# A change to a kernel

A Trainium2 kernel in Tile. Each change is traced through the code before it is run; then its result is given, and at the end why.

## The inputs

From the reference program:

~~~python
D_MODEL = 2048
BATCH = 1
SEQ = 256
DEPTH = 1
RET_HEADS = 4
RET_QK_DIM = 64
RET_V_DIM = 128
RET_WIDTH = RET_HEADS * RET_V_DIM
RET_CHUNK = 128
RET_COLS = 2 * RET_HEADS * RET_QK_DIM + 2 * RET_WIDTH
RWKV_HEADS = 8
RWKV_HEAD_DIM = 64
RWKV_WIDTH = RWKV_HEADS * RWKV_HEAD_DIM
RWKV_DECAY_RANK = 96
RWKV_A_RANK = 96
RWKV_GATE_RANK = 256
RWKV_GN_EPS = 64e-5
RWKV_COLS = 3 * RWKV_WIDTH + RWKV_DECAY_RANK + RWKV_A_RANK + RWKV_GATE_RANK
MOBA_HEADS = 8
MOBA_HEAD_DIM = 128
MOBA_WIDTH = MOBA_HEADS * MOBA_HEAD_DIM
MOBA_BLOCK = 256
MOBA_TOPK = 3
MOBA_Q_CHUNK = 32
MOBA_COLS = 3 * MOBA_WIDTH
NEG_INF = -1e30
MIX_WIDTH = RET_WIDTH + RWKV_WIDTH + MOBA_WIDTH
IN_COLS = RET_COLS + RWKV_COLS + MOBA_COLS
D_FF = 5632
CONV_WIDTH = 3
NORM_EPS = 1e-6
kernel_name = "hybrid_retention_rwkv7_moba_convffn_trunk"
_drawn_inputs = setup_inputs
def setup_inputs(seed: int = 0) -> dict:
    key = jax.random.key(seed)
    ks = jax.random.split(key, 24)
    D, L = D_MODEL, DEPTH
    f32 = jnp.float32
    def nrm(k, shape, scale):
        return jax.random.normal(k, shape, f32) * scale
    ratio = (jnp.arange(RWKV_WIDTH, dtype=f32) / (RWKV_WIDTH - 1)) ** 0.85
    return {
        "x": nrm(ks[0], (BATCH, SEQ, D), 1.0),
        "c": nrm(ks[1], (BATCH, D), 1.0),
        "w_in": nrm(ks[2], (L, D, IN_COLS), D ** -0.5),
        "w_out": nrm(ks[3], (L, MIX_WIDTH, D), MIX_WIDTH ** -0.5),
        "rwkv_mu": jax.random.uniform(ks[4], (L, RWKV_COLS), f32),
        "rwkv_w0": (-6.5 + 5.0 * ratio)[None, :] + nrm(ks[5], (L, RWKV_WIDTH), 0.1),
        "rwkv_w_up": nrm(ks[6], (L, RWKV_DECAY_RANK, RWKV_WIDTH), 0.1 * RWKV_DECAY_RANK ** -0.5),
        "rwkv_a0": nrm(ks[7], (L, RWKV_WIDTH), 0.1),
        "rwkv_a_up": nrm(ks[8], (L, RWKV_A_RANK, RWKV_WIDTH), RWKV_A_RANK ** -0.5),
        "rwkv_g_up": nrm(ks[9], (L, RWKV_GATE_RANK, RWKV_WIDTH), RWKV_GATE_RANK ** -0.5),
        "rwkv_k_k": 0.85 + nrm(ks[10], (L, RWKV_WIDTH), 0.05),
        "rwkv_k_a": 1.0 + nrm(ks[11], (L, RWKV_WIDTH), 0.05),
        "rwkv_r_k": -0.04 + nrm(ks[12], (L, RWKV_HEADS, RWKV_HEAD_DIM), 0.1),
        "rwkv_ln_w": 1.0 + nrm(ks[13], (L, RWKV_WIDTH), 0.05),
        "rwkv_ln_b": nrm(ks[14], (L, RWKV_WIDTH), 0.02),
        "w_ffn_up": nrm(ks[15], (L, D, 2 * D_FF), D ** -0.5),
        "ffn_conv_w": nrm(ks[16], (L, CONV_WIDTH, 2 * D_FF), CONV_WIDTH ** -0.5),
        "ffn_conv_b": nrm(ks[17], (L, 2 * D_FF), 0.02),
        "w_ffn_down": nrm(ks[18], (L, D_FF, D), D_FF ** -0.5),
        "w_ada": nrm(ks[19], (L, D, 6 * D), 0.5 * D ** -0.5),
        "b_ada": nrm(ks[20], (L, 6 * D), 0.02),
        "norm_mix": 1.0 + nrm(ks[21], (L, D), 0.05),
        "norm_ffn": 1.0 + nrm(ks[22], (L, D), 0.05),
        "norm_final": 1.0 + nrm(ks[23], (D,), 0.05),
    }
def setup_inputs(seed=0):
    import zlib
    import numpy as np
    out = dict(_drawn_inputs(seed))
    spreads = {}
    factors = {'rwkv_w_up': 64.0,
     'rwkv_a0': 8.0,
     'rwkv_k_k': 200.0,
     'rwkv_k_a': 8.0,
     'rwkv_ln_w': 64.0,
     'rwkv_ln_b': 200.0,
     'ffn_conv_b': 27.508,
     'norm_mix': 3.893,
     'norm_ffn': 10.114}
    for name, (base, spread) in spreads.items():
        noise = np.random.default_rng([zlib.crc32(name.encode()), seed]).standard_normal(out[name].shape)
        drawn = base * np.exp(spread * noise) if base else spread * noise
        out[name] = __import__('jax').numpy.asarray(drawn.astype(out[name].dtype))
    for name, factor in factors.items():
        out[name] = (out[name] * factor).astype(out[name].dtype)
    return out
~~~

## The kernel

This version passes the check below. Parts that the changes do not touch are left out, as marked.

~~~python
import math
import numpy as np
import concourse.bass as bass
import concourse.tile as tile
from concourse import mybir
F32 = mybir.dt.float32
F32R = mybir.dt.float32r
I32 = mybir.dt.int32
AF = mybir.ActivationFunctionType
OP = mybir.AluOpType
AX = mybir.AxisListType
T = 256
D = 2048
NF = 16
DFF = 5632
NP = DFF // 128
EPS = 1e-6
GN_EPS = 64e-5
KG = 4
R_ORDER = [12, 13, 14, 15, 4, 5, 6, 7, 0, 1, 2, 3, 8, 9, 10, 11] + list(range(16, 28))
OUT_A = [0, 1, 2, 3, 8, 9, 10, 11]
OUT_B = [12, 13, 14, 15, 4, 5, 6, 7]
def weight_order():
    order = {}
    w = []
    for kg in range(NF // KG):
        for t in R_ORDER:
            w += [(t, kg * KG + j) for j in range(KG)]
    for t in range(28, 52):
        w += [(t, k) for k in range(NF)]
    order["in"] = w
    order["out"] = [(t, k) for ks in (OUT_A, OUT_B) for t in range(NF) for k in ks]
    w = []
    for i in range(NP):
        w += [(i, k) for k in range(NF)] + [(NP + i, k) for k in range(NF)]
    order["up"] = w
    order["down"] = [(t, k) for t in range(NF) for k in range(NP)]
    return order
ORDER = weight_order()
VEC = {}
# ... lines 41 to 46 left out
NVEC = _n
CST = {}
# ... lines 49 to 53 left out
NCST = _n
def constants():
# ... lines 56 to 58 left out
    def put(name, a):
        o, w = CST[name]
        c[:, o:o + w] = a
    put("ident", p == i)
    put("blk", p // 64 == i // 64)
    same = p // 32 == i // 32
# ... lines 65 to 73 left out
    dec = np.zeros((128, 4, 384))
    j = np.arange(128)[:, None]
    t = np.arange(256)[None, :]
    for h in range(4):
        lg = math.log1p(-(2.0 ** (-5 - h)))
        d = np.where(t >= j, np.exp(lg * np.maximum(t - j, 0)), 0.0) * 64 ** -0.5
        dec[:, h, :256] = d
        dec[:, h, 256:] = d[:, :128]
    return c.astype(np.float32), dec.reshape(128, -1).astype(np.float32)
RAWB, CONVB, AHEAD = 3, 3, 2
def trunk(tc, A, dump=None):
    nc = tc.nc
    V, S, PE, G = nc.vector, nc.scalar, nc.tensor, nc.gpsimd
    from contextlib import ExitStack
    ctx = ExitStack()
    def pool(name, bufs, **kw):
        return ctx.enter_context(tc.tile_pool(name=name, bufs=bufs, **kw))
    const = pool("const", 1)
    arena = pool("arena", 31)
    stream = pool("stream", 1)
    small = pool("small", 1)
    mid = ctx.enter_context(ExitStack())
    mixer = mid.enter_context(tc.tile_pool(name="mixer", bufs=1))
    psum = pool("psum", 1, space=bass.MemoryType.PSUM)
    ctx.enter_context(tc.manual_schedule())
    count = [0]
    def nm(s):
        count[0] += 1
        return f"{s}{count[0]}"
    def s4(name, dt=F32):
        return arena.tile([128, 4, T], dt, tag="s4", name=nm(name))
    def s2(name, dt=F32):
        return mixer.tile([128, 512], dt, tag="s2", name=nm(name), bufs=6)
    def s1(name, dt=F32):
        return small.tile([128, T], dt, tag="s1", name=nm(name), bufs=8)
    def tiny(name, w, dt=F32, bufs=4):
        return small.tile([128, w], dt, tag=f"t{w}", name=nm(name), bufs=bufs)
    alive = [0]
    def done(n=1):
        alive[0] -= n
    def bank(name="bg"):
        alive[0] += 1
        return psum.tile([128, 512], F32, tag="bg", name=nm(name), bufs=5)
    def flat(ap):
        return ap.rearrange("p a b -> p (a b)")
    def rsqrt(x, w):
        y = tiny("rsy", w)
        a = tiny("rsa", w)
        yi = y.bitcast(I32)
        V.tensor_scalar(yi, x.bitcast(I32), 1, None, op0=OP.logical_shift_right)
        V.tensor_scalar(yi, yi, -1.0, float(0x5F3759DF), op0=OP.mult, op1=OP.add)
        for _ in range(3):
            V.scalar_tensor_tensor(a, y, -0.5, y, op0=OP.mult, op1=OP.mult)
            V.tensor_tensor(a, a, x, op=OP.mult)
            V.scalar_tensor_tensor(y, a, 1.5, y, op0=OP.add, op1=OP.mult)
        return y
    cst = const.tile([128, NCST], F32, name="cst")
    vec = const.tile([128, NVEC], F32, name="vec")
    S.dma_start(vec, A["vec"])
    S.dma_start(cst, A["cst"])
    def K(name, a=0, b=None):
        o, w = CST[name]
        return cst[:, o + a:o + (w if b is None else b)]
    def vv(name, i=0, n=1):
        o, _ = VEC[name]
        return vec[:, o + i:o + i + n]
    ident = K("ident")
    XT = [s4("x") for _ in range(4)]
    for g in range(4):
        nc.sync.dma_start(XT[g], A["xT"][:, 4 * g:4 * g + 4, :])
    stream_items = []
    ada = lambda s, g: [("ada", s, g, q) for q in range(4)]
    wb = {m: len(ORDER[m]) // 16 for m in ORDER}
    def mix(a, b):
        out = []
        n = max(len(a), 1)
        j = 0
        for i, x in enumerate(a):
            out.append(x)
            want = (i + 1) * len(b) // n
            out += b[j:want]
            j = want
        return out + b[j:]
    pairs = lambda g: ada(1, g) + ada(0, g)
    stream_items += pairs(0)
    rb = [("w", "in", b) for b in range(wb["in"])]
    late = []
    for s in (2, 4, 3):
        for g in range(4):
            late += ada(s, g)
    for kg in range(4):
        blocks = rb[7 * kg:7 * kg + 7]
        if kg < 3:
            stream_items += mix(blocks[:5], pairs(kg + 1)) + blocks[5:]
        else:
            stream_items += mix(blocks, late[:8])
    rest = rb[28:] + [("w", "out", b) for b in range(wb["out"])]
    stream_items += mix(rest[:-4], late[8:]) + rest[-4:]
    up = [("w", "up", b) for b in range(wb["up"])]
    stream_items += mix(up, [x for g in range(4) for x in ada(5, g)])
    stream_items += [("w", "down", b) for b in range(wb["down"])]
# ... lines 175 to 177 left out
    def pump():
        while loaded[0] < len(stream_items) and loaded[0] < consumed[0] + RAWB:
            it = stream_items[loaded[0]]
            r = stream.tile([128, 2048], F32, tag="raw", name=nm("raw"), bufs=RAWB)
            if it[0] == "w":
                nc.sync.dma_start(r, A["w_" + it[1]][it[2]])
            else:
                _, s, g, q = it
                nc.sync.dma_start(r, A["w_ada"][(s * 4 + g) * 4 + q])
            raws.append(r)
            loaded[0] += 1
    pump()
    silu_c = const.tile([128, 16], F32, name="silu_c")
    S.activation(silu_c, vv("c", 0, 16), AF.Silu)
    ms = bank("ms")
    for g in range(4):
        sq = s4("sq")
        S.activation(sq, XT[g], AF.Square)
        for j in range(4):
            for h in range(2):
                PE.matmul(ms[:, h:h + 1], sq[:, j, 128 * h:128 * h + 128], K("mean"), start=(g + j + h == 0),
                          stop=(g == 3 and j == 3), skip_group_check=True)
    def norm_bcast(ms, name):
        m = tiny("m", 2)
        V.tensor_scalar(m, ms[:, 0:2], EPS, None, op0=OP.add)
        r = rsqrt(m, 2)
        out = bank(name)
        for h in range(2):
            PE.matmul(out[:, 128 * h:128 * h + 128], r[:, h:h + 1].to_broadcast([128, 128]), ident,
                      start=True, stop=True)
        return out
    rs = norm_bcast(ms, "rs1")
    for g in range(4):
        V.tensor_tensor(XT[g], XT[g], rs[:, None, 0:T].to_broadcast([128, 4, T]), op=OP.mult)
    done(2)
    mod = {s: const.tile([128, 16], F32, name=f"mod{s}") for s in range(6)}
    accs = {}
    def ada_block(s, g, q, raw):
        if q == 0:
            accs[s, g] = stream.tile([128, 512], F32, tag="acc", name=nm("acc"), bufs=2)
        acc = accs[s, g]
        for j in range(4):
            k = 4 * q + j
            src = raw[:, 512 * j:512 * j + 512]
            if k == 0:
                V.tensor_scalar(acc, src, silu_c[:, 0:1], None, op0=OP.mult)
            else:
                V.scalar_tensor_tensor(acc, src, silu_c[:, k:k + 1], acc, op0=OP.mult, op1=OP.add)
    H = {}
    def ada_done(s, g):
        acc = accs.pop((s, g))
        ps = bank("ada")
        for j in range(4):
            PE.matmul(ps[:, j:j + 1], acc[:, 128 * j:128 * j + 128], K("one"), start=True, stop=True)
        m = mod[s][:, 4 * g:4 * g + 4]
        V.tensor_tensor(m, ps[:, 0:4], vv("b_ada", 16 * s + 4 * g, 4), op=OP.add)
        done()
        if s in (1, 4):
            V.scalar_tensor_tensor(m, m, 1.0, vv("norm_mix" if s == 1 else "norm_ffn", 4 * g, 4),
                                   op0=OP.add, op1=OP.mult)
        if s == 0:
            h_group(g, XT[g], mod[1], mod[0])
    def split(x, name):
        hi, lo = s4(name + "hi", F32R), s4(name + "lo", F32R)
        S.copy(hi, x)
        V.tensor_tensor(lo, x, hi.bitcast(F32), op=OP.subtract)
        return hi, lo
    def h_group(g, xn, gain, shift):
        for j in range(4):
            f = 4 * g + j
            V.tensor_scalar(xn[:, j], xn[:, j], gain[:, f:f + 1], shift[:, f:f + 1], op0=OP.mult, op1=OP.add)
        H[g] = split(xn, "h")
    chunks = []
    hooks = {}
    pos = [0]
    part = [0]
    def convert_until(c):
        while len(chunks) <= c and pos[0] < len(stream_items):
            it = stream_items[pos[0]]
            raw = raws[pos[0]]
            if it[0] == "ada":
                _, s, g, q = it
                ada_block(s, g, q, raw)
                if q == 3:
                    hooks.setdefault(len(chunks), []).append(lambda s=s, g=g: ada_done(s, g))
            else:
                half = part[0]
                hi = stream.tile([128, 8, 128], F32R, tag="hi", name=nm("hi"), bufs=CONVB)
                lo = stream.tile([128, 8, 128], F32R, tag="lo", name=nm("lo"), bufs=CONVB)
# ... lines 267 to 276 left out
    proj = {}
    tasks = []
    def group_tile(t):
        g = t // 4
        if g not in proj:
            proj[g] = s4(f"proj{g}_")
        return proj[g][:, t % 4]
    moba_tiles = {}
    def evac_in(t, k, ps):
        if t < 28:
            dst = group_tile(t)
            if k == KG - 1:
                S.copy(dst, ps)
            else:
                V.tensor_tensor(dst, ps, dst, op=OP.add)
            if k == NF - 1:
                if t == R_ORDER[15]:
                    tasks.append((rwkv(), 0))
                if t == R_ORDER[-1]:
                    tasks.append((retention(), 0))
        else:
            m = t - 28
            x = s1("mb")
            S.copy(x, ps)
            moba_tiles[m] = x
            if m % 3 == 2:
                tasks.append((moba(m // 3), 2))
    MIX = {}
    def retention():
        q2k2, vg, gg = proj[4], proj[5], proj[6]
        dec = [arena.tile([128, 2, 384], F32, tag="s4", name=nm("dec")) for _ in range(2)]
        for i in range(2):
            G.dma_start(dec[i], A["dec"][:, 768 * i:768 * i + 768].rearrange("p (a b) -> p a b", a=2))
        S.activation(gg, gg, AF.Silu)
        mixed = MIX[0] = s4("mix_ret")
        ss = const.tile([128, 8], F32, name="ret_ss")
        O = s4("ret_o")
        Ov = O.rearrange("p a b -> p (a b)").rearrange("p (a b) -> p a b", a=8)
        yield 2
        for h in range(4):
            pb = slice(64 * (h % 2), 64 * (h % 2) + 64)
            q, k = q2k2[pb, h // 2], q2k2[pb, 2 + h // 2]
            sc = bank("ret_s")
            PE.matmul(sc[:, 0:256], k[:, 0:128], q, start=True, stop=True)
            PE.matmul(sc[:, 256:384], k[:, 128:256], q[:, 128:256], start=True, stop=True)
            vt = bank("ret_v")
            for j in range(2):
                PE.transpose(vt[:, 128 * j:128 * j + 128], vg[:, h, 128 * j:128 * j + 128], ident)
            yield
            sm = s2("ret_sm")
            V.tensor_tensor(sm[:, 0:384], sc[:, 0:384], dec[h // 2][:, h % 2], op=OP.mult)
            vs = s1("ret_vs")
            S.copy(vs, vt[:, 0:256])
            done(2)
            yield 1
            o = bank("ret_o")
            PE.matmul(o[:, 0:128], sm[:, 0:128], vs[:, 0:128], start=True, stop=True)
            PE.matmul(o[:, 128:256], sm[:, 128:256], vs[:, 0:128], start=True, stop=False)
            PE.matmul(o[:, 128:256], sm[:, 256:384], vs[:, 128:256], start=False, stop=True)
            yield
            junk = s1("ret_j")
            for j in range(2):
                S.activation(junk[:, 128 * j:128 * j + 128], o[:, 128 * j:128 * j + 128], AF.Square,
                             scale=128 ** -0.5, accum_out=ss[:, 2 * h + j:2 * h + j + 1])
            S.copy(Ov[:, 2 * h:2 * h + 2], o[:, 0:256].rearrange("p (a b) -> p a b", a=2))
            done()
            yield 2 * (h < 3)
        m = tiny("rm", 8)
        V.tensor_scalar(m, ss, EPS, None, op0=OP.add)
        r = rsqrt(m, 8)
        V.tensor_tensor(Ov, Ov, r[:, :, None].to_broadcast([128, 8, 128]), op=OP.mult)
        yield 1
        for hh in range(2):
            ot = bank("ret_ot")
            for j in range(4):
                PE.transpose(ot[:, 128 * j:128 * j + 128], Ov[:, 4 * hh + j], ident)
            yield
            V.tensor_tensor(mixed[:, 2 * hh:2 * hh + 2], ot.rearrange("p (a b) -> p a b", a=2),
                            gg[:, 2 * hh:2 * hh + 2], op=OP.mult)
            done()
            yield 1 - hh
    def moba(h):
        q, k, v = (moba_tiles.pop(3 * h + i) for i in range(3))
        slope = 2.0 ** (-(h + 1)) * math.sqrt(128.0)
        scale = 128.0 ** -0.5
        g = 2 + h // 4
        if g not in MIX:
            MIX[g] = s4("mix_moba")
        sc = bank("mo_s")
        PE.matmul(sc[:, 0:256], q[:, 128:256], k, start=True, stop=True)
        PE.matmul(sc[:, 256:384], q[:, 0:128], k[:, 0:128], start=True, stop=True)
        vt = bank("mo_v")
        for j in range(2):
            PE.transpose(vt[:, 128 * j:128 * j + 128], v[:, 128 * j:128 * j + 128], ident)
        yield
        p = s2("mo_p")
        V.scalar_tensor_tensor(p[:, 0:256], K("ndist"), slope, sc[:, 0:256], op0=OP.mult, op1=OP.add)
        V.scalar_tensor_tensor(p[:, 256:384], K("ndist", 128), slope, sc[:, 256:384], op0=OP.mult, op1=OP.add)
        mx = tiny("mx", 2)
        V.tensor_reduce(mx[:, 0:1], p[:, 0:256], axis=AX.X, op=OP.max)
        V.tensor_reduce(mx[:, 1:2], p[:, 256:384], axis=AX.X, op=OP.max)
        V.tensor_scalar(mx, mx, -scale, None, op0=OP.mult)
        vs = s1("mo_vs")
        S.copy(vs, vt[:, 0:256])
        rs = tiny("rs", 2)
        S.activation(p[:, 0:256], p[:, 0:256], AF.Exp, bias=mx[:, 0:1], scale=scale, accum_out=rs[:, 0:1])
        S.activation(p[:, 256:384], p[:, 256:384], AF.Exp, bias=mx[:, 1:2], scale=scale, accum_out=rs[:, 1:2])
        done(2)
        yield
        ri = tiny("ri", 2)
        V.reciprocal(ri, rs)
        V.tensor_scalar(p[:, 0:256], p[:, 0:256], ri[:, 0:1], None, op0=OP.mult)
        V.tensor_scalar(p[:, 256:384], p[:, 256:384], ri[:, 1:2], None, op0=OP.mult)
        yield 1
        pt = bank("mo_pt")
        PE.transpose(pt[:, 0:128], p[:, 256:384], ident)
        PE.transpose(pt[:, 128:256], p[:, 0:128], ident)
        PE.transpose(pt[:, 256:384], p[:, 128:256], ident)
        yield
        ptb = s2("mo_ptb")
        S.copy(ptb[:, 0:384], pt[:, 0:384])
        done()
        yield 1
        o = bank("mo_o")
        PE.matmul(o[:, 0:256], vs[:, 0:128], ptb[:, 0:256], start=True, stop=True)
        PE.matmul(o[:, 128:256], vs[:, 128:256], ptb[:, 256:384], start=False, stop=True, skip_group_check=True)
        yield
        S.copy(MIX[g][:, h % 4], o[:, 0:256])
        done()
    def rwkv():
        omu = const.tile([128, 16], F32, name="omu")
        V.tensor_scalar(omu, vv("mu", 0, 16), -1.0, 1.0, op0=OP.mult, op1=OP.add)
        oka = const.tile([128, 4], F32, name="oka")
        V.tensor_scalar(oka, vv("k_a", 0, 4), -1.0, 1.0, op0=OP.mult, op1=OP.add)
        wua = arena.tile([128, 2, 512], F32, tag="s4", name="wua")
        G.dma_start(wua, A["wua"])
        gup = arena.tile([128, 2, 512], F32, tag="s4", name="gup")
        G.dma_start(gup, A["g_up"])
        def shift(grp):
            x = proj[grp]
            m = s4("rwm")
            for j in range(4):
                t = 4 * grp + j
# ... lines 420 to 459 left out
        gate = s4("gate")
# ... lines 461 to 480 left out
        rnx = arena.tile([128, 2, 8, 64], F32, tag="s4", name="rnx")
# ... lines 482 to 484 left out
        PC = const.tile([128, 4, 8], F32, name="pc")
        R = [arena.tile([128, 8, 128], F32, tag="s4", name=f"R{h}") for h in range(2)]
        vT, bT, kT = (arena.tile([128, 2, 512], F32, tag="s4", name=n) for n in ("vT", "bT", "kT"))
# ... lines 488 to 545 left out
        X = {}
        maskb = K("mask")[:, None, :].to_broadcast([128, 2, T])
        for h in range(2):
            sl = slice(128 * h, 128 * h + 128)
            for f in range(4):
                X[h, f] = arena.tile([128, 2, 512], F32, tag="s4", name=nm("xx"))
# ... lines 552 to 604 left out
        bd = [arena.tile([128, 8, 128], F32, tag="s4", name=f"bd{h}") for h in range(2)]
# ... lines 606 to 615 left out
        for h in range(2):
# ... lines 617 to 651 left out
            yield 1 - h
        if dump:
            dump("R0", R[0]); dump("R1", R[1]); dump("M1", M1)
        U = arena.tile([128, 2, 512], F32, tag="s4", name="U")
        sb = const.tile([128, 4, 128], F32, name="sb")
        pcs = const.tile([128, 4, 64], F32, name="pcs")
        V.memset(sb, 0.0)
        mixed = MIX[1] = s4("mix_rwkv")
        for h in range(2):
            y = psum.tile([128, 512], F32, tag="y", name=f"yps{h}", bufs=1)
# ... lines 662 to 735 left out
            for f in range(4):
                dst = mixed[:, f, sl]
                V.scalar_tensor_tensor(dst, yt[:, 128 * f:128 * f + 128], vv("ln_w", f), bv[:, f, sl],
                                       op0=OP.mult, op1=OP.add)
                V.scalar_tensor_tensor(dst, dst, vv("ln_b", f), gate[:, f, sl], op0=OP.add, op1=OP.mult)
            done()
            yield
    MX = {}
    x1 = []
    def run_tasks(n):
        for _ in range(n):
            for i, (t, need) in enumerate(tasks):
                if alive[0] + need <= 4:
                    break
            else:
                assert not tasks
                return
            tasks.pop(i)
            try:
                need = next(t)
                tasks.append((t, need or 0))
            except StopIteration:
                pass
    def out_start():
        while tasks:
            run_tasks(1)
        if dump:
            for g in range(4):
                dump(f"mix{g}", MIX[g])
        for g in (0, 2):
            MX[g] = split(MIX.pop(g), "mx")
        for g in range(4):
            x = s4("x1")
            G.dma_start(x, A["xT"][:, 4 * g:4 * g + 4, :])
            x1.append(x)
    def out_mid():
        for g in (3, 1):
            MX[g] = split(MIX.pop(g), "mx")
    def evac_out(t, k, ps):
        dst = x1[t // 4][:, t % 4]
        V.scalar_tensor_tensor(dst, ps, mod[2][:, t:t + 1], dst, op0=OP.mult, op1=OP.add)
        if k == OUT_B[-1]:
            norm_acc(t, dst)
    norm = {}
    def norm_acc(t, x):
        if t == 0:
            norm["ps"] = psum.tile([128, 512], F32, tag="y", name=nm("nps"), bufs=1)
        sq = s1("nsq")
        S.activation(sq, x, AF.Square)
        for h in range(2):
            PE.matmul(norm["ps"][:, h:h + 1], sq[:, 128 * h:128 * h + 128], K("mean"), start=(t + h == 0),
                      stop=(t == NF - 1), skip_group_check=True)
    def ffn_start():
        if dump:
            for g in range(4):
                dump(f"x1_{g}", x1[g])
        mid.close()
        tail.append(ctx.enter_context(tc.tile_pool(name="tail", bufs=3, reuse_waits="tile")))
        rs = norm_bcast(norm["ps"], "rs2")
        for g in range(4):
            xn = s4("xn")
            V.tensor_tensor(xn, x1[g], rs[:, None, 0:T].to_broadcast([128, 4, T]), op=OP.mult)
            h_group(g, xn, mod[4], mod[3])
        done()
    GT = {}
    uv = {}
    tail = []
    def evac_up(t, k, ps):
        u = s1("u")
        S.activation(u, ps, AF.Identity, scale=vv("cw2", t), bias=vv("cb", t))
        V.scalar_tensor_tensor(u[:, 1:], ps[:, 0:T - 1], vv("cw1", t), u[:, 1:], op0=OP.mult, op1=OP.add)
        V.scalar_tensor_tensor(u[:, 2:], ps[:, 0:T - 2], vv("cw0", t), u[:, 2:], op0=OP.mult, op1=OP.add)
        if t < NP:
            uv[t] = u
            return
        i = t - NP
        S.activation(u, u, AF.Silu)
        v = uv.pop(i)
        V.tensor_tensor(v, v, u, op=OP.mult)
        if i % 4 == 0:
            g = i // 4
            late = lambda n: tail[0].tile([128, 4, T], F32R, tag="gt", name=nm(n))
            GT[g] = (late("ghi") if g == 10 else s4("ghi", F32R), late("glo") if g >= 9 else s4("glo", F32R))
        hi, lo = GT[i // 4]
        S.copy(hi[:, i % 4], v)
        V.tensor_tensor(lo[:, i % 4], v, hi[:, i % 4].bitcast(F32), op=OP.subtract)
    def evac_down(t, k, ps):
        dst = x1[t // 4][:, t % 4]
        V.scalar_tensor_tensor(dst, ps, mod[5][:, t:t + 1], dst, op0=OP.mult, op1=OP.add)
        norm_acc(t, dst)
    def finish():
        rs = norm_bcast(norm["ps"], "rs3")
        for t in range(NF):
            dst = x1[t // 4][:, t % 4]
            V.scalar_tensor_tensor(dst, dst, vv("norm_final", t), rs[:, 0:T], op0=OP.mult, op1=OP.mult)
            if t % 4 == 3:
                nc.sync.dma_start(A["outT"][:, t - 3:t + 1, :], x1[t // 4])
    def operands(m, k):
        src = H if m in ("in", "up") else MX if m == "out" else GT
        hi, lo = src[k // 4]
        return hi[:, k % 4], lo[:, k % 4]
    evac = {"in": evac_in, "out": evac_out, "up": evac_up, "down": evac_down}
    n_chunks = sum(len(w) for w in ORDER.values()) // 8
    first_out = len(ORDER["in"]) // 8
    first_up = first_out + len(ORDER["out"]) // 8
    first_down = first_up + len(ORDER["up"]) // 8
    hooks.setdefault(first_out, []).append(out_start)
    hooks.setdefault(first_out + 16, []).append(out_mid)
    hooks.setdefault(first_up, []).append(ffn_start)
    ends = {"in": None, "out": (OUT_A[-1], OUT_B[-1]), "up": (NF - 1,), "down": (NP - 1,)}
    starts = {"in": None, "out": (OUT_A[0], OUT_B[0]), "up": (0,), "down": (0,)}
    cur = [None]
    for c in range(n_chunks):
        convert_until(c + AHEAD)
        for f in hooks.pop(c, []):
            f()
        m, base, whi, wlo = chunks[c]
        ready = []
        for j in range(8):
            t, k = ORDER[m][base + j]
            if m == "in":
                first = k % KG == 0 if t < 28 else k == 0
                last = k % KG == KG - 1 if t < 28 else k == NF - 1
            else:
                first, last = k in starts[m], k in ends[m]
            if first:
                cur[0] = psum.tile([128, T], F32, tag="mm", name=nm("mm"), bufs=2)
            ps = cur[0]
            hi, lo = operands(m, k)
            PE.matmul(ps, whi[:, j], hi, start=first, stop=False)
            PE.matmul(ps, whi[:, j], lo, start=False, stop=False)
            PE.matmul(ps, wlo[:, j], hi, start=False, stop=last)
            if last:
                ready.append((t, k, ps))
        for t, k, ps in ready:
            evac[m](t, k, ps)
        run_tasks(2 if m == "in" else 3)
    finish()
    ctx.close()
_INS = ["vec", "cst", "dec", "xT", "w_ada", "w_in", "w_out", "w_up", "w_down", "wua", "g_up"]
def layouts(inputs):
# ... lines 877 to 897 left out
    wua = np.zeros((128, 2, 512), np.float32)
    wua[0:96, 0] = f["rwkv_w_up"][0]
    wua[96, 0] = f["rwkv_w0"][0]
    wua[0:96, 1] = f["rwkv_a_up"][0]
    a["wua"] = wua
    a["g_up"] = np.ascontiguousarray(f["rwkv_g_up"][0].reshape(2, 128, 512).transpose(1, 0, 2))
    w = f["w_ada"][0].reshape(4, 4, 128, 6, 4, 512)
    a["w_ada"] = np.ascontiguousarray(w.transpose(3, 4, 0, 2, 1, 5)).reshape(96, 128, 2048)
    def cut(w, order, kt):
        n = w.shape[1] // 128
        t = w.reshape(kt, 128, n, 128)
        ks = np.array([k for _, k in order])
        ts = np.array([c for c, _ in order])
        blocks = t[ks, :, ts, :].reshape(-1, 16, 128, 128)
        return np.ascontiguousarray(blocks.transpose(0, 2, 1, 3)).reshape(-1, 128, 2048)
    wi = f["w_in"][0]
    p = np.zeros((D, 52 * 128), np.float32)
# ... lines 915 to 926 left out
def kernel(**inputs):
# ... lines 928 to 931 left out
    A = {n: nc.dram_tensor(n, arrays[n].shape, F32, kind="ExternalInput").ap() for n in _INS}
    A["outT"] = nc.dram_tensor("outT", (128, NF, T), F32, kind="ExternalOutput").ap()
# ... lines 934 to 939 left out
~~~

## The check

Each version is built for the chip and then run in the instruction-level simulator with its race detector on. The run must end, and the outputs must be finite and agree with the reference within bounds. A version can fail by a data race, a semaphore race, a deadlock, NaN or inf, wrong values, a read of memory that it has not written, or a refusal by the build. The simulator fills memory that was never written with NaN and refuses most reads of bytes that still belong to an earlier tile. Tile gives a tile its slot at its first write; tiles of one tag take their slots in the order in which the code first writes them, while other ready work may be reordered; a deadlock over slots is found when the kernel is built.

## Change 1, to the kernel above

~~~diff
--- before.py
+++ after.py
@@ -16,25 +16,39 @@
 NP = DFF // 128
 EPS = 1e-6
 GN_EPS = 64e-5
-KG = 4
 R_ORDER = [12, 13, 14, 15, 4, 5, 6, 7, 0, 1, 2, 3, 8, 9, 10, 11] + list(range(16, 28))
-OUT_A = [0, 1, 2, 3, 8, 9, 10, 11]
-OUT_B = [12, 13, 14, 15, 4, 5, 6, 7]
+M_ORDER = list(range(28, 52))
+OUT_A = [0, 1, 2, 3, 8, 9, 10, 11, 12, 13, 14, 15]
+OUT_B = [4, 5, 6, 7]
+SPLIT_UP = 21
 def weight_order():
-    order = {}
-    w = []
-    for kg in range(NF // KG):
-        for t in R_ORDER:
-            w += [(t, kg * KG + j) for j in range(KG)]
-    for t in range(28, 52):
-        w += [(t, k) for k in range(NF)]
-    order["in"] = w
-    order["out"] = [(t, k) for ks in (OUT_A, OUT_B) for t in range(NF) for k in ks]
-    w = []
-    for i in range(NP):
-        w += [(i, k) for k in range(NF)] + [(NP + i, k) for k in range(NF)]
-    order["up"] = w
-    order["down"] = [(t, k) for t in range(NF) for k in range(NP)]
+    def run(t, ks, part):
+        return [(t, k, k == ks[0], k == ks[-1], part) for k in ks]
+    order = {m: [] for m in ("in", "out", "up", "down")}
+    ks = [list(range(4 * g, 4 * g + 4)) for g in range(4)]
+    for g in range(4):
+        half = M_ORDER[12 * (g - 1):12 * g] if g in (1, 2) else []
+        for i, t in enumerate(R_ORDER):
+            order["in"] += run(t, ks[g], (0, 1, 1, 2)[g])
+            if half and i % 7 in (1, 3, 6):
+                order["in"] += run(half.pop(0), ks[0] + ks[1], 0)
+        for t in half:
+            order["in"] += run(t, ks[0] + ks[1], 0)
+    for t in M_ORDER:
+        order["in"] += run(t, ks[2] + ks[3], 2)
+    for part, k in ((0, OUT_A), (2, OUT_B)):
+        for t in range(NF):
+            order["out"] += run(t, k, part)
+    for part, k in zip((0, 1, 1), ks):
+        for i in range(SPLIT_UP):
+            order["up"] += run(i, k, part) + run(NP + i, k, part)
+    for i in range(max(SPLIT_UP, NP - SPLIT_UP)):
+        if i < SPLIT_UP:
+            order["up"] += run(i, ks[3], 2) + run(NP + i, ks[3], 2)
+        if SPLIT_UP + i < NP:
+            order["up"] += run(SPLIT_UP + i, list(range(NF)), 3) + run(NP + SPLIT_UP + i, list(range(NF)), 3)
+    for t in range(NF):
+        order["down"] += run(t, list(range(NP)), 3)
     return order
 ORDER = weight_order()
 VEC = {}
@@ -80,6 +94,7 @@
         dec[:, h, :256] = d
         dec[:, h, 256:] = d[:, :128]
     return c.astype(np.float32), dec.reshape(128, -1).astype(np.float32)
+ADA = {"mix": 0, "ffn": 32, "g1": 64, "g2": 80}
 RAWB, CONVB, AHEAD = 3, 3, 2
 def trunk(tc, A, dump=None):
     nc = tc.nc
@@ -89,13 +104,12 @@
     def pool(name, bufs, **kw):
         return ctx.enter_context(tc.tile_pool(name=name, bufs=bufs, **kw))
     const = pool("const", 1)
-    arena = pool("arena", 31)
+    arena = pool("arena", 30)
     stream = pool("stream", 1)
     small = pool("small", 1)
     mid = ctx.enter_context(ExitStack())
     mixer = mid.enter_context(tc.tile_pool(name="mixer", bufs=1))
     psum = pool("psum", 1, space=bass.MemoryType.PSUM)
-    ctx.enter_context(tc.manual_schedule())
     count = [0]
     def nm(s):
         count[0] += 1
@@ -105,7 +119,7 @@
     def s2(name, dt=F32):
         return mixer.tile([128, 512], dt, tag="s2", name=nm(name), bufs=6)
     def s1(name, dt=F32):
-        return small.tile([128, T], dt, tag="s1", name=nm(name), bufs=8)
+        return mixer.tile([128, T], dt, tag="s1", name=nm(name), bufs=8)
     def tiny(name, w, dt=F32, bufs=4):
         return small.tile([128, w], dt, tag=f"t{w}", name=nm(name), bufs=bufs)
     alive = [0]
@@ -113,7 +127,7 @@
         alive[0] -= n
     def bank(name="bg"):
         alive[0] += 1
-        return psum.tile([128, 512], F32, tag="bg", name=nm(name), bufs=5)
+        return psum.tile([128, 512], F32, tag="bg", name=nm(name), bufs=4)
     def flat(ap):
         return ap.rearrange("p a b -> p (a b)")
     def rsqrt(x, w):
@@ -141,9 +155,6 @@
     XT = [s4("x") for _ in range(4)]
     for g in range(4):
         nc.sync.dma_start(XT[g], A["xT"][:, 4 * g:4 * g + 4, :])
-    stream_items = []
-    ada = lambda s, g: [("ada", s, g, q) for q in range(4)]
-    wb = {m: len(ORDER[m]) // 16 for m in ORDER}
     def mix(a, b):
         out = []
         n = max(len(a), 1)
@@ -154,24 +165,23 @@
             out += b[j:want]
             j = want
         return out + b[j:]
-    pairs = lambda g: ada(1, g) + ada(0, g)
-    stream_items += pairs(0)
-    rb = [("w", "in", b) for b in range(wb["in"])]
-    late = []
-    for s in (2, 4, 3):
-        for g in range(4):
-            late += ada(s, g)
-    for kg in range(4):
-        blocks = rb[7 * kg:7 * kg + 7]
-        if kg < 3:
-            stream_items += mix(blocks[:5], pairs(kg + 1)) + blocks[5:]
-        else:
-            stream_items += mix(blocks, late[:8])
-    rest = rb[28:] + [("w", "out", b) for b in range(wb["out"])]
-    stream_items += mix(rest[:-4], late[8:]) + rest[-4:]
-    up = [("w", "up", b) for b in range(wb["up"])]
-    stream_items += mix(up, [x for g in range(4) for x in ada(5, g)])
-    stream_items += [("w", "down", b) for b in range(wb["down"])]
+    ada = lambda kind, *gs: [("ada", kind, g, q) for g in gs for q in range(8)]
+    blk = {m: [("w", m, b) for b in range(len(ORDER[m]) // 16)] for m in ORDER}
+    stream_items = ada("mix", 0)
+    win, out = blk["in"], blk["out"]
+    stream_items += mix(win[:6], ada("mix", 1)) + win[6:7]
+    stream_items += mix(win[7:18], ada("mix", 2)) + win[18:20]
+    stream_items += mix(win[20:31], ada("mix", 3)) + win[31:33]
+    stream_items += mix(win[33:], ada("g1", 0, 1))
+    stream_items += mix(out[:12], ada("ffn", 0)) + out[12:]
+    up = blk["up"]
+    n = 8 * SPLIT_UP
+    cut = [i * n // 16 for i in range(5)]
+    for g in range(3):
+        part = up[cut[g]:cut[g + 1]]
+        stream_items += mix(part[:-2], ada("ffn", g + 1)) + part[-2:]
+    stream_items += mix(up[cut[3]:], ada("g2", 0, 1))
+    stream_items += blk["down"]
     raws = []
     loaded = [0]
     consumed = [0]
@@ -182,21 +192,26 @@
             if it[0] == "w":
                 nc.sync.dma_start(r, A["w_" + it[1]][it[2]])
             else:
-                _, s, g, q = it
-                nc.sync.dma_start(r, A["w_ada"][(s * 4 + g) * 4 + q])
+                _, kind, g, q = it
+                nc.sync.dma_start(r, A["w_ada"][ADA[kind] + 8 * g + q])
             raws.append(r)
             loaded[0] += 1
     pump()
     silu_c = const.tile([128, 16], F32, name="silu_c")
     S.activation(silu_c, vv("c", 0, 16), AF.Silu)
-    ms = bank("ms")
+    xsq = s4("xsq")
     for g in range(4):
-        sq = s4("sq")
+        sq = xsq if g == 0 else s4("sq")
         S.activation(sq, XT[g], AF.Square)
+        if g:
+            V.tensor_tensor(xsq, xsq, sq, op=OP.add)
+    def mean_square():
+        ms = bank("ms")
         for j in range(4):
             for h in range(2):
-                PE.matmul(ms[:, h:h + 1], sq[:, j, 128 * h:128 * h + 128], K("mean"), start=(g + j + h == 0),
-                          stop=(g == 3 and j == 3), skip_group_check=True)
+                PE.matmul(ms[:, h:h + 1], xsq[:, j, 128 * h:128 * h + 128], K("mean"), start=(j + h == 0),
+                          stop=(j == 3), skip_group_check=True)
+        return ms
     def norm_bcast(ms, name):
         m = tiny("m", 2)
         V.tensor_scalar(m, ms[:, 0:2], EPS, None, op0=OP.add)
@@ -206,46 +221,65 @@
             PE.matmul(out[:, 128 * h:128 * h + 128], r[:, h:h + 1].to_broadcast([128, 128]), ident,
                       start=True, stop=True)
         return out
-    rs = norm_bcast(ms, "rs1")
-    for g in range(4):
-        V.tensor_tensor(XT[g], XT[g], rs[:, None, 0:T].to_broadcast([128, 4, T]), op=OP.mult)
-    done(2)
-    mod = {s: const.tile([128, 16], F32, name=f"mod{s}") for s in range(6)}
+    XN = {"mix": XT}
+    RS = {}
+    def norm_scale(ms, kind):
+        ps = norm_bcast(ms, "rs")
+        RS[kind] = small.tile([128, T], F32, tag="rs", name="rs_" + kind)
+        S.copy(RS[kind], ps[:, 0:T])
+        done()
+    mod = {n: const.tile([128, 16], F32, name=f"mod_{n}") for n in ("mix_gain", "mix_shift", "ffn_gain", "ffn_shift",
+                                                                    "g1", "g2")}
     accs = {}
-    def ada_block(s, g, q, raw):
+    H = {}
+    def ada_block(kind, g, q, raw):
+        if kind == "mix" and g == 0 and q == 4:
+            norm_scale(mean_square(), "mix")
+            done()
         if q == 0:
-            accs[s, g] = stream.tile([128, 512], F32, tag="acc", name=nm("acc"), bufs=2)
-        acc = accs[s, g]
-        for j in range(4):
-            k = 4 * q + j
-            src = raw[:, 512 * j:512 * j + 512]
+            accs[kind, g] = stream.tile([128, 1024], F32, tag="acc", name=nm("acc"), bufs=1)
+        acc = accs[kind, g]
+        for j in range(2):
+            k = 2 * q + j
+            src = raw[:, 1024 * j:1024 * j + 1024]
             if k == 0:
                 V.tensor_scalar(acc, src, silu_c[:, 0:1], None, op0=OP.mult)
             else:
                 V.scalar_tensor_tensor(acc, src, silu_c[:, k:k + 1], acc, op0=OP.mult, op1=OP.add)
-    H = {}
-    def ada_done(s, g):
-        acc = accs.pop((s, g))
+    def ada_done(kind, g):
+        acc = accs.pop((kind, g))
         ps = bank("ada")
-        for j in range(4):
+        for j in range(8):
             PE.matmul(ps[:, j:j + 1], acc[:, 128 * j:128 * j + 128], K("one"), start=True, stop=True)
-        m = mod[s][:, 4 * g:4 * g + 4]
-        V.tensor_tensor(m, ps[:, 0:4], vv("b_ada", 16 * s + 4 * g, 4), op=OP.add)
+        if kind in ("g1", "g2"):
+            V.tensor_tensor(mod[kind][:, 8 * g:8 * g + 8], ps[:, 0:8], vv("b_ada", 32 + 48 * (kind == "g2") + 8 * g, 8),
+                            op=OP.add)
+            done()
+            return
+        o = 0 if kind == "mix" else 48
+        sh, gn = (mod[kind + n][:, 4 * g:4 * g + 4] for n in ("_shift", "_gain"))
+        V.tensor_tensor(gn, ps[:, 4:8], vv("b_ada", o + 16 + 4 * g, 4), op=OP.add)
+        V.scalar_tensor_tensor(gn, gn, 1.0, vv("norm_" + kind, 4 * g, 4), op0=OP.add, op1=OP.mult)
+        V.tensor_tensor(sh, ps[:, 0:4], vv("b_ada", o + 4 * g, 4), op=OP.add)
         done()
-        if s in (1, 4):
-            V.scalar_tensor_tensor(m, m, 1.0, vv("norm_mix" if s == 1 else "norm_ffn", 4 * g, 4),
-                                   op0=OP.add, op1=OP.mult)
-        if s == 0:
-            h_group(g, XT[g], mod[1], mod[0])
+        if kind in XN:
+            h_group(kind, g)
     def split(x, name):
         hi, lo = s4(name + "hi", F32R), s4(name + "lo", F32R)
         S.copy(hi, x)
         V.tensor_tensor(lo, x, hi.bitcast(F32), op=OP.subtract)
         return hi, lo
-    def h_group(g, xn, gain, shift):
+    def h_group(kind, g):
+        x = XN[kind][g]
+        xn = x if kind == "mix" else s4("xn")
+        V.tensor_tensor(xn, x, RS[kind][:, None, :].to_broadcast([128, 4, T]), op=OP.mult)
         for j in range(4):
             f = 4 * g + j
-            V.tensor_scalar(xn[:, j], xn[:, j], gain[:, f:f + 1], shift[:, f:f + 1], op0=OP.mult, op1=OP.add)
+            gain, shift = (mod[kind + n][:, f:f + 1] for n in ("_gain", "_shift"))
+            if j % 2:
+                S.activation(xn[:, j], xn[:, j], AF.Identity, scale=gain, bias=shift)
+            else:
+                V.tensor_scalar(xn[:, j], xn[:, j], gain, shift, op0=OP.mult, op1=OP.add)
         H[g] = split(xn, "h")
     chunks = []
     hooks = {}
@@ -256,10 +290,10 @@
             it = stream_items[pos[0]]
             raw = raws[pos[0]]
             if it[0] == "ada":
-                _, s, g, q = it
-                ada_block(s, g, q, raw)
-                if q == 3:
-                    hooks.setdefault(len(chunks), []).append(lambda s=s, g=g: ada_done(s, g))
+                _, kind, g, q = it
+                ada_block(kind, g, q, raw)
+                if q == 7:
+                    hooks.setdefault(len(chunks), []).append(lambda kind=kind, g=g: ada_done(kind, g))
             else:
                 half = part[0]
                 hi = stream.tile([128, 8, 128], F32R, tag="hi", name=nm("hi"), bufs=CONVB)
@@ -282,30 +316,31 @@
             proj[g] = s4(f"proj{g}_")
         return proj[g][:, t % 4]
     moba_tiles = {}
-    def evac_in(t, k, ps):
+    def evac_in(t, part, ps):
         if t < 28:
             dst = group_tile(t)
-            if k == KG - 1:
-                S.copy(dst, ps)
-            else:
-                V.tensor_tensor(dst, ps, dst, op=OP.add)
-            if k == NF - 1:
-                if t == R_ORDER[15]:
-                    tasks.append((rwkv(), 0))
-                if t == R_ORDER[-1]:
-                    tasks.append((retention(), 0))
         else:
-            m = t - 28
-            x = s1("mb")
-            S.copy(x, ps)
-            moba_tiles[m] = x
-            if m % 3 == 2:
-                tasks.append((moba(m // 3), 2))
+            if part == 0:
+                moba_tiles[t] = s4("mb") if t % 4 == 0 else moba_tiles[t - t % 4]
+            dst = moba_tiles[t][:, t % 4]
+        if part == 0:
+            S.copy(dst, ps)
+        else:
+            V.tensor_tensor(dst, ps, dst, op=OP.add)
+        if part == 2:
+            if t == R_ORDER[15]:
+                tasks.append((rwkv(), 0))
+            if t == R_ORDER[-1]:
+                tasks.append((retention(), 0))
+            if t >= 28 and t % 3 == 0:
+                tasks.append((moba((t - 28) // 3), 2))
     MIX = {}
+    finished = set()
     def retention():
         q2k2, vg, gg = proj[4], proj[5], proj[6]
         dec = [arena.tile([128, 2, 384], F32, tag="s4", name=nm("dec")) for _ in range(2)]
         for i in range(2):
+            S.copy(dec[i][:, 0, 0:1], gg[:, 0, 0:1])
             G.dma_start(dec[i], A["dec"][:, 768 * i:768 * i + 768].rearrange("p (a b) -> p a b", a=2))
         S.activation(gg, gg, AF.Silu)
         mixed = MIX[0] = s4("mix_ret")
@@ -355,8 +390,9 @@
                             gg[:, 2 * hh:2 * hh + 2], op=OP.mult)
             done()
             yield 1 - hh
+        finished.add(0)
     def moba(h):
-        q, k, v = (moba_tiles.pop(3 * h + i) for i in range(3))
+        q, k, v = (moba_tiles[28 + 3 * h + i][:, (28 + 3 * h + i) % 4] for i in range(3))
         slope = 2.0 ** (-(h + 1)) * math.sqrt(128.0)
         scale = 128.0 ** -0.5
         g = 2 + h // 4
@@ -403,14 +439,18 @@
         yield
         S.copy(MIX[g][:, h % 4], o[:, 0:256])
         done()
+        if h % 4 == 3:
+            finished.add(g)
     def rwkv():
         omu = const.tile([128, 16], F32, name="omu")
         V.tensor_scalar(omu, vv("mu", 0, 16), -1.0, 1.0, op0=OP.mult, op1=OP.add)
         oka = const.tile([128, 4], F32, name="oka")
         V.tensor_scalar(oka, vv("k_a", 0, 4), -1.0, 1.0, op0=OP.mult, op1=OP.add)
         wua = arena.tile([128, 2, 512], F32, tag="s4", name="wua")
+        S.copy(wua[:, 0, 0:1], proj[3][:, 3, 0:1])
         G.dma_start(wua, A["wua"])
         gup = arena.tile([128, 2, 512], F32, tag="s4", name="gup")
+        S.copy(gup[:, 0, 0:1], proj[3][:, 3, 0:1])
         G.dma_start(gup, A["g_up"])
         def shift(grp):
             x = proj[grp]
@@ -653,8 +693,8 @@
         if dump:
             dump("R0", R[0]); dump("R1", R[1]); dump("M1", M1)
         U = arena.tile([128, 2, 512], F32, tag="s4", name="U")
-        sb = const.tile([128, 4, 128], F32, name="sb")
-        pcs = const.tile([128, 4, 64], F32, name="pcs")
+        sb = mixer.tile([128, 4, 128], F32, name="sb")
+        pcs = mixer.tile([128, 4, 64], F32, name="pcs")
         V.memset(sb, 0.0)
         mixed = MIX[1] = s4("mix_rwkv")
         for h in range(2):
@@ -740,12 +780,13 @@
                 V.scalar_tensor_tensor(dst, dst, vv("ln_b", f), gate[:, f, sl], op0=OP.add, op1=OP.mult)
             done()
             yield
+        finished.add(1)
     MX = {}
     x1 = []
     def run_tasks(n):
         for _ in range(n):
             for i, (t, need) in enumerate(tasks):
-                if alive[0] + need <= 4:
+                if alive[0] + need <= 3:
                     break
             else:
                 assert not tasks
@@ -756,31 +797,31 @@
                 tasks.append((t, need or 0))
             except StopIteration:
                 pass
+    def run_until(ready):
+        while tasks and not ready():
+            run_tasks(1)
     def out_start():
-        while tasks:
-            run_tasks(1)
-        if dump:
-            for g in range(4):
-                dump(f"mix{g}", MIX[g])
-        for g in (0, 2):
-            MX[g] = split(MIX.pop(g), "mx")
         for g in range(4):
             x = s4("x1")
+            S.copy(x[:, 0, 0:1], proj[6][:, 3, 0:1])
             G.dma_start(x, A["xT"][:, 4 * g:4 * g + 4, :])
             x1.append(x)
+        for g in (0, 2, 3):
+            run_until(lambda: g in finished)
+            MX[g] = split(MIX.pop(g), "mx")
     def out_mid():
-        for g in (3, 1):
-            MX[g] = split(MIX.pop(g), "mx")
-    def evac_out(t, k, ps):
+        run_until(lambda: 1 in finished)
+        MX[1] = split(MIX.pop(1), "mx")
+    def evac_out(t, part, ps):
         dst = x1[t // 4][:, t % 4]
-        V.scalar_tensor_tensor(dst, ps, mod[2][:, t:t + 1], dst, op0=OP.mult, op1=OP.add)
-        if k == OUT_B[-1]:
+        V.scalar_tensor_tensor(dst, ps, mod["g1"][:, t:t + 1], dst, op0=OP.mult, op1=OP.add)
+        if part == 2:
             norm_acc(t, dst)
     norm = {}
     def norm_acc(t, x):
         if t == 0:
             norm["ps"] = psum.tile([128, 512], F32, tag="y", name=nm("nps"), bufs=1)
-        sq = s1("nsq")
+        sq = small.tile([128, T], F32, tag="nsq", name=nm("nsq"), bufs=2)
         S.activation(sq, x, AF.Square)
         for h in range(2):
             PE.matmul(norm["ps"][:, h:h + 1], sq[:, 128 * h:128 * h + 128], K("mean"), start=(t + h == 0),
@@ -790,38 +831,48 @@
             for g in range(4):
                 dump(f"x1_{g}", x1[g])
         mid.close()
-        tail.append(ctx.enter_context(tc.tile_pool(name="tail", bufs=3, reuse_waits="tile")))
-        rs = norm_bcast(norm["ps"], "rs2")
-        for g in range(4):
-            xn = s4("xn")
-            V.tensor_tensor(xn, x1[g], rs[:, None, 0:T].to_broadcast([128, 4, T]), op=OP.mult)
-            h_group(g, xn, mod[4], mod[3])
-        done()
+        tail.append(ctx.enter_context(tc.tile_pool(name="tail", bufs=4, reuse_waits="tile")))
+        norm_scale(norm["ps"], "ffn")
+        XN["ffn"] = x1
+        H.clear()
+        h_group("ffn", 0)
     GT = {}
     uv = {}
     tail = []
-    def evac_up(t, k, ps):
-        u = s1("u")
+    UP = {}
+    def evac_up(t, part, ps):
+        i = t % NP
+        if part == 0:
+            if i % 2 == 0 and t < NP:
+                UP[i // 2] = s4("up")
+            S.copy(UP[i // 2][:, 2 * (i % 2) + t // NP], ps)
+            return
+        if part < 3:
+            sb = UP[i // 2][:, 2 * (i % 2) + t // NP]
+            V.tensor_tensor(sb, ps, sb, op=OP.add)
+            if part == 1:
+                return
+            ps = sb
+        u = tail[0].tile([128, T], F32, tag="u", name=nm("u"), bufs=5)
         S.activation(u, ps, AF.Identity, scale=vv("cw2", t), bias=vv("cb", t))
         V.scalar_tensor_tensor(u[:, 1:], ps[:, 0:T - 1], vv("cw1", t), u[:, 1:], op0=OP.mult, op1=OP.add)
         V.scalar_tensor_tensor(u[:, 2:], ps[:, 0:T - 2], vv("cw0", t), u[:, 2:], op0=OP.mult, op1=OP.add)
         if t < NP:
             uv[t] = u
             return
-        i = t - NP
         S.activation(u, u, AF.Silu)
         v = uv.pop(i)
         V.tensor_tensor(v, v, u, op=OP.mult)
-        if i % 4 == 0:
-            g = i // 4
+        g = i // 4
+        if g not in GT:
             late = lambda n: tail[0].tile([128, 4, T], F32R, tag="gt", name=nm(n))
-            GT[g] = (late("ghi") if g == 10 else s4("ghi", F32R), late("glo") if g >= 9 else s4("glo", F32R))
-        hi, lo = GT[i // 4]
+            GT[g] = (late("ghi") if g in (5, 6) else s4("ghi", F32R), late("glo") if g in (5, 6) else s4("glo", F32R))
+        hi, lo = GT[g]
         S.copy(hi[:, i % 4], v)
         V.tensor_tensor(lo[:, i % 4], v, hi[:, i % 4].bitcast(F32), op=OP.subtract)
-    def evac_down(t, k, ps):
+    def evac_down(t, part, ps):
         dst = x1[t // 4][:, t % 4]
-        V.scalar_tensor_tensor(dst, ps, mod[5][:, t:t + 1], dst, op0=OP.mult, op1=OP.add)
+        V.scalar_tensor_tensor(dst, ps, mod["g2"][:, t:t + 1], dst, op0=OP.mult, op1=OP.add)
         norm_acc(t, dst)
     def finish():
         rs = norm_bcast(norm["ps"], "rs3")
@@ -840,10 +891,8 @@
     first_up = first_out + len(ORDER["out"]) // 8
     first_down = first_up + len(ORDER["up"]) // 8
     hooks.setdefault(first_out, []).append(out_start)
-    hooks.setdefault(first_out + 16, []).append(out_mid)
+    hooks.setdefault(first_out + 2 * len(OUT_A), []).append(out_mid)
     hooks.setdefault(first_up, []).append(ffn_start)
-    ends = {"in": None, "out": (OUT_A[-1], OUT_B[-1]), "up": (NF - 1,), "down": (NP - 1,)}
-    starts = {"in": None, "out": (OUT_A[0], OUT_B[0]), "up": (0,), "down": (0,)}
     cur = [None]
     for c in range(n_chunks):
         convert_until(c + AHEAD)
@@ -852,24 +901,19 @@
         m, base, whi, wlo = chunks[c]
         ready = []
         for j in range(8):
-            t, k = ORDER[m][base + j]
-            if m == "in":
-                first = k % KG == 0 if t < 28 else k == 0
-                last = k % KG == KG - 1 if t < 28 else k == NF - 1
-            else:
-                first, last = k in starts[m], k in ends[m]
+            t, k, first, last, stage = ORDER[m][base + j]
             if first:
-                cur[0] = psum.tile([128, T], F32, tag="mm", name=nm("mm"), bufs=2)
+                cur[0] = psum.tile([128, T], F32, tag="mm", name=nm("mm"), bufs=3)
             ps = cur[0]
             hi, lo = operands(m, k)
             PE.matmul(ps, whi[:, j], hi, start=first, stop=False)
             PE.matmul(ps, whi[:, j], lo, start=False, stop=False)
             PE.matmul(ps, wlo[:, j], hi, start=False, stop=last)
             if last:
-                ready.append((t, k, ps))
-        for t, k, ps in ready:
-            evac[m](t, k, ps)
-        run_tasks(2 if m == "in" else 3)
+                ready.append((t, stage, ps))
+        for t, stage, ps in ready:
+            evac[m](t, stage, ps)
+        run_tasks(4)
     finish()
     ctx.close()
 _INS = ["vec", "cst", "dec", "xT", "w_ada", "w_in", "w_out", "w_up", "w_down", "wua", "g_up"]
@@ -901,13 +945,18 @@
     wua[0:96, 1] = f["rwkv_a_up"][0]
     a["wua"] = wua
     a["g_up"] = np.ascontiguousarray(f["rwkv_g_up"][0].reshape(2, 128, 512).transpose(1, 0, 2))
-    w = f["w_ada"][0].reshape(4, 4, 128, 6, 4, 512)
-    a["w_ada"] = np.ascontiguousarray(w.transpose(3, 4, 0, 2, 1, 5)).reshape(96, 128, 2048)
+    w = f["w_ada"][0].reshape(8, 2, 128, 6, 2048)
+    def norm_pair(i):
+        v = w[:, :, :, i:i + 2].reshape(8, 2, 128, 2, 4, 512)
+        return v.transpose(4, 0, 2, 1, 3, 5).reshape(32, 128, 2048)
+    def gate(i):
+        return w[:, :, :, i].reshape(8, 2, 128, 2, 1024).transpose(3, 0, 2, 1, 4).reshape(16, 128, 2048)
+    a["w_ada"] = np.concatenate([norm_pair(0), norm_pair(3), gate(2), gate(5)])
     def cut(w, order, kt):
         n = w.shape[1] // 128
         t = w.reshape(kt, 128, n, 128)
-        ks = np.array([k for _, k in order])
-        ts = np.array([c for c, _ in order])
+        ks = np.array([o[1] for o in order])
+        ts = np.array([o[0] for o in order])
         blocks = t[ks, :, ts, :].reshape(-1, 16, 128, 128)
         return np.ascontiguousarray(blocks.transpose(0, 2, 1, 3)).reshape(-1, 128, 2048)
     wi = f["w_in"][0]
~~~

### Trace

1. The hunks, in order.
- `weight_order` now emits `(t, k, first, last, part)`. `KG` and the `starts`/`ends` tables go.
- Arena goes from 31 to 30 slots of 4096 B. `manual_schedule` goes.
- `s1` moves from `small` to `mixer`; tag `bg` goes from 5 to 4 banks; `mm` from 2 to 3.
- The stream list and `w_ada` layout change: 8 items per group, and `acc` is 1 buffer of 1024 columns.
- The norm is split into `xsq`, `mean_square`, `norm_scale` and `RS`; `h_group` alternates V and S.
- `evac_in` sums parts, and moba tiles become six s4 tiles. One-element S copies precede the `dec`, `wua`, `gup` and `x1` DMAs.
- `sb` and `pcs` move to `mixer`; the task limit drops to 3; `finished` and `run_until` replace the full drain.
- `evac_up` has parts and `UP`; `tail` has 4 `gt` and 5 `u` buffers; `layouts` follows.

2. PSUM: `bg` 4 + `mm` 3 + `y` 1 = 8 banks, exactly the eight the Trainium skill gives. This fits.

3. SBUF, changed pools, KiB per partition.
- Before: arena 124, `acc` 4, `s1` 8, `s2` 12, `sb` and `pcs` 3, total 151.
- After: arena 120, `acc` 4, `nsq` 2, `rs` 1, `mixer` 12+8+3 = 23, total 150.
- `mod` keeps six 64 B tiles.
- `tail` is 16+5 = 21, opened after `mid.close()` frees 23. Space does not grow.

4. Is `H[g]` ready when `in` wants it? Entries: g=0 gives 28·4 = 112 (7 blocks); g=1 adds 12 runs of 8, 13 blocks (to 20); g=2 13 (to 33); g=3 7 (to 40); the M tail 12 (to 52).
- `mix(win[:6], ada("mix",1))` ends with 12 chunks made, so its hook is at chunk 12; g=1 starts at 14.
- The next hooks are at 36 (needed at 40) and 62 (needed at 66).
- First-half M runs use k 0 to 7 and occur at g=1 and 2, after `H[1]`.

5. Do runs that straddle chunks break? At i=6, seven 4-entry runs misalign the following 8-entry run. `cur[0]` persists across chunks and is replaced only on `first`, so the group stays in one `mm` tile. The pattern `i % 7 in (1, 3, 6)` pops 12 per half, giving 24 M tiles.

6. `moba_tiles`: t=28 has `t % 4 == 0` and creates the tile; 29 to 31 take `moba_tiles[28]`. Part 0 copies, part 2 adds. Heads start at t=30, 33, …, 51, that is (51-28)//3 = 7. Each head's q, k and v have had part 2 by then.

7. Ada data: `norm_pair` orders axes g, q, p, j, (shift, scale), 512. So `src` has shift in columns 0:512 and scale in 512:1024. `ps[:, 0:4]` goes to shift with bias `o + 4*g`, and `ps[:, 4:8]` to gain with bias `o + 16 + 4*g`. For ffn, o=48 gives 48 and 64, rows 3 and 4. g1 uses 32 and g2 80, rows 2 and 5. DRAM offsets 0, 32, 64, 80 match the concatenation. k = 2q+j agrees with `reshape(8, 2, 128, …)`.

8. `acc` has one buffer. At c=0, `convert_until(2)` does eight mix-0 items, win 0 (2 chunks), then mix-1 q=0, whose `V.tensor_scalar(acc…)` comes before the hook `ada_done("mix", 0)` that last reads the old `acc`. Is that a cycle? In one strict code order across all engines it would be. But the write is on VectorE and the `ada_done` matmuls are TensorE work needing only a `bg` bank and the finished `acc`, so they can go ahead and release it. The same holds for g1 group 1 after group 0. The held raw buffer is not an input of `ada_done`.

9. Norm: `norm_scale` runs at q=4 of the first group, before its `h_group`. `RS["ffn"]` reuses the single `rs` slot after the last mix `h_group`. In `mean_square` only the first matmul has `start`, which clears the bank's bits; column 1 then overwrites on a clear bit, as the Trainium skill describes, provided TensorE keeps the order. Both write one PSUM tile, whose bank is tracked as one.

10. Out: OUT_A is 12 k's over 16 tiles, 192 entries, 24 chunks. `out_mid` at `first_out + 24` supplies `MX[1]`, exactly k 4 to 7. `finished` is added after the last write of each MIX. The g1 hooks land no later than chunk 104, before the first `evac_out`.

11. Up: 168 entries per part. Hooks for ffn 1, 2 and 3 land at relative chunks 16, 38 and 58; parts begin at 21, 42 and 63. `H[1..3]` exist in time. Part 0 writes `UP` before any add. 21 pairs give 11 UP tiles.

12. Arena in `up`: x1 4, H 8, UP 11, GT growing; g 5 and 6 live in `tail`.
- i=0: 4+8+11+2 = 25.
- i=12: UP 5, GT 12, total 29. i=15: UP 4, GT 14, total 30.
- i=16: UP 3, GT 16, total 31, one too many at `lo`. Does it lock? `UP[8]` is last read by the `u` activations and adds of i=17. Those need `mm` banks and `u` slots; only v of i=16 is held among five. They run ahead, free `UP[8]`, and `lo` gets its slot.
- i=19, g=10: UP 1, GT 18, total 31; `UP[10]` is freed by i=20 in the same way.
- End: 4+8+18 = 30.

13. Arena in the `in` tail. When `rwkv` starts: H 8, proj 7, moba 6, total 21 of 30. The old code had 15 of 31. `rwkv` later holds `R` 2, `vT/bT/kT` 3, eight `X` tiles and more, and the lines between are left out. A blocked X write would also hold back later s4 tiles (MIX) and fill `bg` banks. Then `ada_done` for g1 could stop, and with one `acc` the raw stream too, so that H is never released. Whether `rwkv` reaches X before moba tiles and H are released depends on unseen yields. The risk stays open. In its favour, moba tiles are released head by head and the M matmuls need only `mm` banks and the stream.

14. Banks: a task runs only if `alive[0] + need <= 3`, leaving the fourth for `ada`. Moba's need of 2 starts at alive ≤ 1. An unseen `rwkv` need of 4 would trip the assert; the visible ones reach 2.

15. The marker copies: `S.copy(dec[i][:, 0, 0:1], …)`, then a DMA over the whole tile, is a tracked write after write. `proj[6][:, 3]` is written by part 2 before either reader. The `wua` marker reads `proj[3][:, 3]`, t=15, also final. No unwritten byte is read.

16. Weighing: values, indices, banks and space close. The exposed access is the s4 first write near capacity. In `up` it closes by the i=17 and i=20 reads that release `UP`; in the `in` tail it cannot be counted. A pass is the likelier forecast, with a slot deadlock the main alternative.

Verdict before the run: it passes the check (chance of passing: 62 in 100).

### Result

The version passed the check.

## Why change 1 passed

A near version deadlocked:

~~~text
DeadlockException: Deadlock detected!
Tile glo1520_10838 (needed by I-10840, InstTensorTensor from kernel.py::851) is waiting for a slot of tag 's4' of pool 'arena' (bufs=29); all of that tag's slots are held by ghi1097_7225, ghi1135_7523, ghi1173_7821, ghi1216_8175, ghi1277_8706, ghi1337_9236, ghi1397_9766, ghi1458_10306, ghi1519_10837, glo1098_7226, glo1136_7524, glo1174_7822, glo1217_8176, glo1278_8707, glo1338_9237, glo1398_9767, glo1459_10307, hhi1027_6670, hhi1074_7030, hhi972_6290, hhi975_6300, hlo1028_6671, hlo1075_7031, hlo973_6291, hlo976_6301, x1738_4656, x1739_4658, x1740_4660, x1741_4662.
[cut]
~~~

From that version to this one (the hunks that bear on the fault; 14 others are left out):

~~~diff
--- before.py
+++ after.py
@@ -102,5 +105,5 @@
         return ctx.enter_context(tc.tile_pool(name=name, bufs=bufs, **kw))
     const = pool("const", 1)
-    arena = pool("arena", 29)
+    arena = pool("arena", 30)
     stream = pool("stream", 1)
     small = pool("small", 1)
@@ -807,15 +832,9 @@
                 dump(f"x1_{g}", x1[g])
         mid.close()
-        tail.append(ctx.enter_context(tc.tile_pool(name="tail", bufs=3, reuse_waits="tile")))
-        rs = norm_bcast(norm["ps"], "rs2")
-        XN["ffn"] = []
+        tail.append(ctx.enter_context(tc.tile_pool(name="tail", bufs=4, reuse_waits="tile")))
+        norm_scale(norm["ps"], "ffn")
+        XN["ffn"] = x1
         H.clear()
-        for g in range(4):
-            xn = s4("xn")
-            V.tensor_tensor(xn, x1[g], rs[:, None, 0:T].to_broadcast([128, 4, T]), op=OP.mult)
-            XN["ffn"].append(xn)
-            if g < 2:
-                h_group("ffn", g)
-        done()
+        h_group("ffn", 0)
     GT = {}
     uv = {}
@@ -843,9 +864,9 @@
         v = uv.pop(i)
         V.tensor_tensor(v, v, u, op=OP.mult)
-        if i % 4 == 0:
-            g = i // 4
+        g = i // 4
+        if g not in GT:
             late = lambda n: tail[0].tile([128, 4, T], F32R, tag="gt", name=nm(n))
-            GT[g] = (late("ghi") if g == 10 else s4("ghi", F32R), late("glo") if g >= 9 else s4("glo", F32R))
-        hi, lo = GT[i // 4]
+            GT[g] = (late("ghi") if g in (5, 6) else s4("ghi", F32R), late("glo") if g in (5, 6) else s4("glo", F32R))
+        hi, lo = GT[g]
         S.copy(hi[:, i % 4], v)
         V.tensor_tensor(lo[:, i % 4], v, hi[:, i % 4].bitcast(F32), op=OP.subtract)
~~~

The place that the message names is tag `s4` of `arena` late in the up projection; the `in` tail cannot be counted from the printed lines. Four `x1` tiles last until `finish`, eight `H` tiles until the last up matmul, and every `GT` tile until the down projection. The code's own lifetimes decide this: long-lived tiles must fit the slots, and any excess must have a reader that can still run.

The near version's message lists exactly those tiles: 4 `x1`, 8 `hhi`/`hlo`, 9 `ghi` and 8 `glo`, 29 in all, with `glo1520` the thirtieth. Its line put `ghi` in `tail` only for `g == 10` and `glo` only for `g >= 9`, so 10 + 9 `GT` tiles plus 12 asked for 31 slots of 29. No holder could be released before that write.

Here `late("ghi") if g in (5, 6)`, and the same test for `glo`, puts four tiles in `tail`, whose `bufs=4` holds them. That leaves 4 + 8 + 18 = 30, the new `pool("arena", 30)`. The excess is brief: `UP` tiles bring the count to 31 at i=16 and at group 10, and reads at i=17 and i=20 release one, as the passing build shows is reachable.

On a chip. No chip run of this version is shown, and a pass in the simulator leaves that open.

The trace in hindsight. The forecast was right. Step 12 decided it, with its end count of 4 + 8 + 18 = 30 and the release of `UP[8]` and `UP[10]` by later reads.

One number in step 12 is false: "i=15: UP 4, GT 14, total 30". Group 9 is first written by i=36, after i=15 has made the last reads of `UP[7]` in code order, so the count there is UP 3, GT 14, total 29.

Steps 13 and 14 rested on left-out lines of `rwkv`. The pass settles, for the build and this simulator run, the `in` tail slots, the bank limit and the single `acc` buffer of step 8.

To carry over. When a change reassigns long-lived tiles between pools, count per tag the tiles that cannot be released before the next first write, and for each temporary excess name the later read that frees a slot and check that it can run first.
